# A change to a kernel

A Trainium2 kernel in raw Bass. Each change is traced through the code before it is run; then its result is given, and at the end why.

## The inputs

From the reference program:

~~~python
D_MODEL = 1024
BATCH = 1
SEQ = 512
DEPTH = 2
N_MIXERS = 2
HEAD_DIM = 128
N_MAIN_HEADS = 12
N_MEM_HEADS = 4
N_MEM = 256
INNER = (N_MAIN_HEADS + N_MEM_HEADS) * HEAD_DIM
MAIN_W = N_MAIN_HEADS * HEAD_DIM
MEM_W = N_MEM_HEADS * HEAD_DIM
RET_KEY_DIM = HEAD_DIM // 2
BLOCK_Q = 128
RET_CHUNK = 128
ROPE_BASE = 10000.0
EPS = 1e-6
NEG = -1e30
FOX_IN = 3 * MAIN_W + N_MAIN_HEADS + MEM_W + INNER
RET_IN = 2 * N_MAIN_HEADS * RET_KEY_DIM + MAIN_W + MEM_W + INNER
N_FOX = len(range(0, DEPTH, N_MIXERS))
N_RET = len(range(1, DEPTH, N_MIXERS))
DEPTH_2 = 1
GRID_W = 64
CTX_LEN = 256
D_HYENA = 512
D_GLA = D_MODEL - D_HYENA
GLA_HEADS = 4
GLA_DK = D_GLA // 2
GLA_DV = D_GLA
GLA_HEAD_DK = GLA_DK // GLA_HEADS
GLA_HEAD_DV = GLA_DV // GLA_HEADS
GATE_RANK = 16
GATE_NORMALIZER = 16.0
GLA_CHUNK = 64
SHORT_CONV = 3
FILTER_EMB = 33
FILTER_BANDS = (FILTER_EMB - 1) // 2
FILTER_HIDDEN = 64
FAST_DECAY_PCT = 0.3
SLOW_DECAY_PCT = 1.5
DECAY_TARGET = 1e-2
D_FF = 4 * D_MODEL
def setup_inputs(seed=0):
    out = dict(first_inputs(seed))
    for name, value in second_inputs(seed + 1).items():
        if name != "x":
            out[name + "_2"] = value
    return out
def setup_inputs(seed=0):
    import zlib
    import numpy as np
    out = dict(_drawn_inputs(seed))
    spreads = {}
    factors = {'mem_norm_g': 8.0,
     'ctx_2': 3.322,
     'c_ctx_2': 4.573,
     'conv_b_2': 4.389,
     'gk_w_fwd_2': 3.048,
     'gk_b_fwd_2': 8.0,
     'gk_w_bwd_2': 4.036,
     'gk_b_bwd_2': 8.0,
     'gla_norm_2': 8.0,
     'norm_mlp_2': 3.795}
    for name, (base, spread) in spreads.items():
        noise = np.random.default_rng([zlib.crc32(name.encode()), seed]).standard_normal(out[name].shape)
        drawn = base * np.exp(spread * noise) if base else spread * noise
        out[name] = __import__('jax').numpy.asarray(drawn.astype(out[name].dtype))
    for name, factor in factors.items():
        out[name] = (out[name] * factor).astype(out[name].dtype)
    return out
~~~

## The kernel

This version passes the check below. Parts that the changes do not touch are left out, as marked.

~~~python
import math
from contextlib import ExitStack
import numpy as np
import concourse.bass as bass
from concourse import mybir
ALU = mybir.AluOpType
ACT = mybir.ActivationFunctionType
AX = mybir.AxisListType
F32 = mybir.dt.float32
F32R = mybir.dt.float32r
BF16 = mybir.dt.bfloat16
U32 = mybir.dt.uint32
KB = 1024
BASE = 16640
NRAW, NW = 5, 3
T = 512
# ... lines 17 to 31 left out
class Line:
    def __init__(self, count):
        self.count, self.work, self.seen = count, [], {}
    def wait(self, *marks):
        for c, v in marks:
            if self.seen.get(c, 0) < v:
                self.seen[c] = v
                self.work.append((None, c.sem, v))
    def quiet(self, f, *a, after=(), **k):
        self.wait(*after)
        self.work.append((f, a, k, None, 0))
    def do(self, f, *a, after=(), **k):
        self.wait(*after)
        self.count.n += 1
        self.work.append((f, a, k, self.count.sem, 1))
        return (self.count, self.count.n)
    def dma(self, f, dst, src, count, after=()):
        self.wait(*after)
        count.n += 16
        self.work.append((f, (dst, src), {}, count.sem, 16))
# ... lines 52 to 60 left out
class Tiles(list):
    def __init__(self):
        super().__init__()
        self.high = []
class Bank:
    def __init__(self, ap):
        self.ap, self.free = ap, ()
OUT2 = ((0, 0), (1, 0), (2, 0), (0, 1), (1, 1), (2, 1), (3, 0), (3, 1))
def weight_plan():
    plan = []
    def pair(w, k0, k1, cols):
        for k in range(k0, k1, 4):
            plan.append(("w", w, k, cols))
    def ada(i):
        plan.append(("ada", i // 8, i % 8, None))
# ... lines 76 to 78 left out
    plan.append(("f", "fox", 0, None))
# ... lines 80 to 83 left out
    for l, j in ((0, 2), (0, 3), (1, 0)):
        kv(l, j)
        ada(left.pop())
    pair("fox", 0, 8, (4876,))
    ada(left.pop())
    ada(left.pop())
    for l, j in ((1, 1), (1, 2)):
        kv(l, j)
        ada(left.pop())
    pair("fox", 0, 8, (5132 + 1792,))
    ada(left.pop())
    ada(left.pop())
    kv(1, 3)
    ada(left.pop())
    for p in range(6):
        for cols in (1536 + 256 * p, 256 * p, 3072 + 256 * p, 5132 + 256 * p):
            pair("fox", 0, 8, (cols,))
            ada(left.pop())
    for n in range(4):
        for k in (12, 0, 4, 8):
            pair("out0", k, k + 4, (256 * n,))
            if left:
                ada(left.pop())
# ... lines 107 to 116 left out
    plan.append(("g", "in2", 0, None))
# ... lines 118 to 121 left out
    def up(g):
        for n in range(4):
            pair("up", 0, 8, (1024 * g + 256 * n,))
# ... lines 125 to 127 left out
    up(0)
    for g in range(1, 4):
        up(g)
        down(g - 1)
    down(3)
    return plan
# ... lines 134 to 136 left out
def build(nc, a, out, stack):
    V, S, G, PE, SP = nc.vector, nc.scalar, nc.gpsimd, nc.tensor, nc.sync
    sems = []
    def count(name):
        c = Count(stack.enter_context(nc.semaphore(name)))
        sems.append(c)
        return c
    def at(name, shape, kb, dt=F32, extra=0):
        return nc.alloc_sbuf_tensor_at(name, shape, dt, offset=BASE + int(kb * KB) + extra)
# ... lines 146 to 154 left out
    raw = at("raw", [128, NRAW, 1024], 0)
    wh = at("wh", [128, NW, 1024], 20, F32R)
    wl = at("wl", [128, NW, 1024], 32, F32R)
    X = at("X", [128, 8, T], 44)
    HH = at("HH", [128, 8, T], 60, F32R)
    HL = at("HL", [128, 8, T], 76, F32R)
# ... lines 161 to 165 left out
    ones = at("ones", [128, 128], 164.5)
# ... lines 167 to 171 left out
    for n, w in (("eps", 8), ("sc", 8), ("scc", 8), ("mod", 48), ("modc", 16), ("gx", 8), ("gxc", 8), ("gx2", 8), ("gfx", 8),
# ... lines 173 to 176 left out
    eps, mod, modc = small["eps"], small["mod"], small["modc"]
# ... lines 178 to 180 left out
    def copy(dst, src, after=()):
        return act.do(S.activation, dst, src, ACT.Copy, after=after)
    def copy_scaled(dst, src, scale, after=()):
        return act.do(S.activation, dst, src, ACT.Copy, scale=scale, after=after)
    def afn(dst, src, f, after=(), **k):
        return act.do(S.activation, dst, src, f, after=after, **k)
    def tt(dst, x, y, op, after=()):
        return dve.do(V.tensor_tensor, dst, x, y, op, after=after)
    def ts(dst, x, s1, s2, op0, op1=None, after=()):
        if op1 is None:
            return dve.do(V.tensor_scalar, dst, x, s1, None, op0, after=after)
        return dve.do(V.tensor_scalar, dst, x, s1, s2, op0, op1, after=after)
    def stt(dst, x, s, y, op0, op1, after=()):
        return dve.do(V.scalar_tensor_tensor, out=dst, in0=x, scalar=s, in1=y, op0=op0, op1=op1, after=after)
    def vcopy(dst, src, after=()):
        return dve.do(V.tensor_copy, dst, src, after=after)
    def mm(dst, w, x, start, stop, after=(), mark=False):
        f = pe.do if mark else pe.quiet
        return f(PE.matmul, dst, w, x, start=start, stop=stop, skip_group_check=True, after=after)
    def tr(dst, x, after=(), mark=False):
        f = pe.do if mark else pe.quiet
        return f(PE.transpose, dst, x, ident[:, :], after=after)
    bank = [Bank(psum[:, i, :]) for i in range(8)]
    lot = [0]
    def halves(t, h_dst, l_dst, after, bias=None):
        return low_half(t, h_dst, l_dst, high_half(t, h_dst, after, bias), after, bias)
    def high_half(t, h_dst, after, bias=None):
        if bias is None:
            return copy(h_dst, t, after=after)
        return afn(h_dst, t, ACT.Identity, bias=bias, after=after)
    def low_half(t, h_dst, l_dst, m, after, bias=None):
        if bias is not None:
            return stt(l_dst, t, bias, h_dst.bitcast(F32), ALU.add, ALU.subtract, after=[m, *after])
        lot[0] += 1
        if lot[0] % 3:
            return pool.do(G.tensor_tensor, l_dst, t, h_dst.bitcast(F32), ALU.subtract, after=[m, *after])
        return tt(l_dst, t, h_dst.bitcast(F32), ALU.subtract, after=[m, *after])
    plan = weight_plan()
    raw_free = [[] for _ in range(NRAW)]
    w_free = [[] for _ in range(NW)]
    landed, ready = {}, {}
    st = {"split": 0, "raw": 0, "take": 0, "nsplit": 0}
    later = []
    ada_acc = [at("ada%d" % i, [128, 1024], o) for i, o in enumerate((140, 144, 201.5, 104))]
    ada_mark, ada_free = [None] * 4, [[], [], [], []]
    silu_c = []
    def load_raw():
        i = st["raw"]
        if i >= len(plan):
            return
        st["raw"] += 1
        s = i % NRAW
        landed[i] = sp.dma(SP.dma_start, raw[:, s, :], a["wst"][i], s_raw[s], after=raw_free[s])
    def ada_reduce(which, dst, bias, h):
        def go():
            b = bank[6 + h]
            for j in range(4):
                k = tr(b.ap[:, 128 * j:128 * j + 128], ada_acc[which][:, 512 * h + 128 * j:512 * h + 128 * j + 128],
                       after=[ada_mark[which], *b.free], mark=(j == 3))
            r = dve.do(V.tensor_reduce, dst[:, 4 * h:4 * h + 4],
                       b.ap.rearrange("p (j q) -> p j q", j=4), AX.X, ALU.add, after=[k])
            b.free = [r]
            ada_free[which] = [k]
            if h:
                ada_done.append(tt(dst, dst, bias, ALU.add, after=[r]))
        return go
    ada_done = []
    def ada(g, k, s, m):
        targets = [((0, 2, 0, 2, 2, 2)[g], small["sc"])] + ([((1, 3)[g], small["scc"])] if g < 2 else [])
        while k == 0 and g > 3 and later:
            later.pop(0)[1]()
        for w, c in targets:
            acc = ada_acc[w][:, :]
            if k == 0:
                m2 = ts(acc, raw[:, s, :], c[:, 0:1], None, ALU.mult, after=[m, *silu_c, *ada_free[w]])
            else:
                m2 = stt(acc, raw[:, s, :], c[:, k:k + 1], acc, ALU.mult, ALU.add, after=[m, ada_mark[w]])
            ada_mark[w] = m2
        raw_free[s] = [m2]
        if k == 7:
            for i, (w, _) in enumerate(targets):
# ... lines 262 to 267 stand in the diff
            return False
        st["split"] += 1
        s, m = i % NRAW, landed[i]
        kind = plan[i][0]
        if kind == "ada":
            ada(plan[i][1], plan[i][2], s, m)
            load_raw()
            return split_next()
        u = st["nsplit"]
        st["nsplit"] += 1
        q = u % NW
        m1 = copy(wh[:, q, :], raw[:, s, :], after=[m, *w_free[q]])
        if u < 73 or st.get("low"):
            m2 = tt(wl[:, q, :], raw[:, s, :], wh[:, q, :].bitcast(F32), ALU.subtract, after=[m1, *w_free[q]])
# ... lines 282 to 287 stand in the diff
    def take():
        u = st["take"]
        st["take"] += 1
        while st["nsplit"] <= u + 2 and split_next():
            pass
        while later and later[0][0] <= u:
            later.pop(0)[1]()
        return u % NW, ready[u]
    def release(q, m):
        w_free[q] = [m]
    def features(xh, xl, kts, n, first, last, after, banks, slot=None, by_k=False, hooks=None):
        q, (mh, ml) = slot or take()
        w = [wh[:, q, :].rearrange("p (k n) -> p k n", k=4), wl[:, q, :].rearrange("p (k n) -> p k n", k=4)]
        halved = isinstance(after, Tiles)
        if by_k:
            for k in range(4):
                kk = kts[k]
                for nt in range(2):
                    b, wa, wb = banks[nt], w[0][:, k, 128 * nt:128 * nt + 128], w[1][:, k, 128 * nt:128 * nt + 128]
                    s0 = first and k == 0
                    mm(b.ap[:, 0:n], wa, xh[:, kk, 0:n], s0, False, after=[mh, after.high[kk], *(b.free if s0 else ())])
                    mm(b.ap[:, 0:n], wb, xh[:, kk, 0:n], False, False, after=[ml])
                for nt in range(2):
                    b, wa = banks[nt], w[0][:, k, 128 * nt:128 * nt + 128]
                    e = mm(b.ap[:, 0:n], wa, xl[:, kk, 0:n], False, last and k == 3, mark=(k == 3), after=[after[kk]])
                    b.done = e
        for nt in range(0 if by_k else 2):
            b = banks[nt]
            for k in range(4):
                wa = w[0][:, k, 128 * nt:128 * nt + 128]
                kk = kts[k]
                s0 = first and k == 0
                af = [mh, *([after.high[kk]] if halved else after)] + (list(b.free) if s0 else [])
                mm(b.ap[:, 0:n], wa, xh[:, kk, 0:n], s0, False, after=af)
                mm(b.ap[:, 0:n], wa, xl[:, kk, 0:n], False, False, after=[after[kk]] if halved else ())
            if hooks:
                hooks.pop(0)()
# ... lines 325 to 327 left out
            banks[nt].done = e
            if nt == 1 and slot is None:
                release(q, e)
            if hooks:
                hooks.pop(0)()
        if by_k and slot is None:
            release(q, e)
    def tokens(xh, xl, nt_tok, kh, after, banks, slot=None):
        q, m = slot or take()
        w = [wh[:, q, :].rearrange("p (k n) -> p k n", k=4), wl[:, q, :].rearrange("p (k n) -> p k n", k=4)]
        for t in range(nt_tok):
            b = banks[t // 2]
            o = b.ap[:, 256 * (t % 2):256 * (t % 2) + 256]
            for k in range(4):
                kk = 4 * kh + k
                s0 = kh == 0 and k == 0
                af = [*m, *([after[kk]] if isinstance(after, Tiles) else after)] + (list(b.free) if s0 else [])
# ... lines 345 to 348 left out
            b.done = e
        return q, m, e
    def unit_f(xh, xl, n=T, after=(), banks=None, by_k=False, beside=None, hooks=None):
        banks = banks or bank[0:2]
        for kh in range(2):
            features(xh, xl, range(4 * kh, 4 * kh + 4), n, kh == 0, kh == 1, after, banks, by_k=by_k and (kh == 0 or by_k > 1), hooks=hooks)
            if kh == 0 and beside:
                beside()
# ... lines 357 to 367 left out
    def slot_128(q, m, w, xh, xl, n, after, b):
        for k in range(8):
            hi, lo = ([after.high[k]], [after[k]]) if after else ((), ())
# ... lines 371 to 373 left out
        b.done = e
# ... lines 375 to 377 left out
    R = at("R", [128, T], C0 + 38)
# ... lines 379 to 381 left out
    M = {}
    tfree = [[], []]
    turn = [0]
    def temp():
        turn[0] += 1
        i = turn[0] % 2
        return i, (T1, T2)[i], tfree[i]
    def add_square(t, n, first, after, acc=None, scale=1.0, name="acc"):
        acc = acc or ACC
        i, q, tf = temp()
        m = afn(q[:, 0:n], t, ACT.Square, after=[*after, *tf], scale=scale)
        if first:
            m = vcopy(acc[:, 0:n], q[:, 0:n], after=[m, *M.get(name + " free", [])])
        else:
            m = tt(acc[:, 0:n], acc[:, 0:n], q[:, 0:n], ALU.add, after=[m, M[name]])
        tfree[i] = [m]
        M[name] = m
    def last_square(t, after):
        i, q, tf = temp()
        M["last"] = i, q, afn(q[:, :], t, ACT.Square, after=[*after, *tf])
    def rstd(src, after, n, dim, dst, dst_free, b):
        last = M.pop("last", None)
        e = mm(b.ap[:, 0:n], ones[:, :], src, True, last is None, after=[*after, *b.free, M["cst"]], mark=True)
        if last:
            i, q, m = last
            e = mm(b.ap[:, 0:n], ones[:, :], q[:, 0:n], False, True, after=[m], mark=True)
            tfree[i] = [e]
        m = afn(dst, b.ap[:, 0:n], ACT.Ln, after=[e, M["eps"], *dst_free], scale=1.0 / dim, bias=eps[:, 0:1])
        b.free = [m]
        return e, afn(dst, dst, ACT.Exp, after=[m], scale=-0.5)
    def acc_rstd(n, free=(), b=bank[6]):
        e, m = rstd(ACC[:, 0:n], [M["acc"]], n, 1024, R[:, 0:n], [*M.get("R free", []), *free], b)
        M["acc free"] = [e]
        return m
    def normed(src, g, rm, n, xh, xl, after, bias=None, ks=range(8), before=None, scale=None):
        scale = scale or R
        ms, low = Tiles(), []
        def finish_low():
            i, *a = low.pop()
            if k < 2:
                lot[0] = 2
            ms.append(low_half(*a))
            tfree[i] = [ms[-1]]
        for k in ks:
            mb = [before(k)] if before else []
            i, t, tf = temp()
            m = stt(t[:, 0:n], src[:, k, 0:n], g(k), scale[:, 0:n], ALU.mult, ALU.mult, after=[rm, *tf, *after, *mb])
            b = None if bias is None else bias(k)
            mh = high_half(t[:, 0:n], xh[:, k, 0:n], [m, *after], b)
            ms.high.append(mh)
            if low:
                finish_low()
            low.append((i, t[:, 0:n], xh[:, k, 0:n], xl[:, k, 0:n], mh, [m, *after], b))
        if low:
            finish_low()
            M["R free"] = [m]
        return ms
# ... lines 439 to 444 left out
    m_xs = [sp.dma(SP.dma_start, X[:, 2 * i:2 * i + 2, :], a["xT"][:, 2 * i:2 * i + 2, :], s_x[i]) for i in range(4)]
# ... lines 446 to 448 left out
    m_cst = sp.dma(SP.dma_start, ones[:, :], a["cst"][:, 128:256], s_c[0])
# ... lines 450 to 457 left out
    def scaled_halves(src, g, k, xh, xl, ms, m_in, free=()):
        m = copy_scaled(xh[:, k, :], src[:, k, :], P(g, k), [m_in, m_par, *free])
        ms.high.append(m)
        ms.append(stt(xl[:, k, :], src[:, k, :], P(g, k), xh[:, k, :].bitcast(F32), ALU.mult, ALU.subtract, after=[m]))
    x_h, mem_h = Tiles(), Tiles()
    split_next()
    for k in range(8):
        scaled_halves(X, "g0", k, HH, HL, x_h, m_xs[k // 2])
    split_next()
    q, m, w = take_128()
    for k in range(8):
        add_square(X[:, k, :], T, k == 0, [m_xs[k // 2]])
    for k in range(8):
        scaled_halves(MX, "gm", k, MH, ML, mem_h, m_mem[k // 4])
    f_done = slot_128(q, m, w, HH, HL, T, x_h, bank[4])
    release(q, f_done)
    unit_f(HH, HL)
# ... lines 475 to 477 left out
    def scales(acc, name, n, dst, c, b, b2, free=()):
        e = mm(b.ap[:, 0:n], ones[:, :], acc[:, 0:n], True, True, after=[M[name], m_cst, *b.free], mark=True)
        w = n // 128
        for t in range(w):
            e2 = mm(b2.ap[:, t:t + 1], acc[:, 128 * t:128 * t + 128], ones[:, 0:1], t == 0, t == w - 1,
                    after=[*b2.free], mark=(t == w - 1))
        M[name + " free"] = [e2]
        m = afn(dst, b.ap[:, 0:n], ACT.Ln, after=[e, M["eps"], *free], scale=1.0 / 1024, bias=eps[:, 0:1])
        m2 = afn(rcol[:, c:c + w], b2.ap[:, 0:w], ACT.Ln, after=[e2], scale=1.0 / 1024, bias=eps[:, 0:1])
        b.free, b2.free = [m], [m2]
        return afn(dst, dst, ACT.Exp, after=[m], scale=-0.5), afn(rcol[:, c:c + w], rcol[:, c:c + w], ACT.Exp, after=[m2], scale=-0.5)
    M["kv", 0], M["kv", 1] = [], []
    def mem_keys(l, j, b, beside=None):
        for kh in range(2):
            q, (mh, ml) = take()
            w = [v[:, q, :].rearrange("p (k n) -> p k n", k=4) for v in (wh, wl)]
            for nt in range(2):
                o = b.ap[:, 256 * nt:256 * nt + 256]
                for k in range(4):
                    kk = 4 * kh + k
                    s0 = kh == 0 and k == 0
                    wa = w[0][:, k, 128 * nt:128 * nt + 128]
                    mm(o, wa, MH[:, kk, :], s0 and nt == 0, False, after=[mh, mem_h.high[kk], *(b.free if s0 else ())])
                    mm(o, wa, ML[:, kk, :], False, False, after=[mem_h[kk]])
# ... lines 502 to 507 left out
        def keep():
            m = tt(km[l][:, 2 * j:2 * j + 2, :], b.ap.rearrange("p (n t) -> p n t", n=2), RM[:, 0:1, :].to_broadcast([128, 2, 256]),
                   ALU.mult, after=[e, M["rm"]])
            b.free = [m]
            M["kv", l].append(m)
        return keep
    def mem_values(l, j, b):
        unit_t(MH, ML, 2, mem_h, [b])
        for t in range(2):
            m = copy_scaled(vm[l][:, t, 256 * j:256 * j + 256], b.ap[:, 256 * t:256 * t + 256], rcol[:, t:t + 1],
                            [b.done, M["rm col"]])
        b.free = [m]
        M["kv", l].append(m)
# ... lines 521 to 531 left out
    def gate_in(j, after, dst, r=None):
        i, t, tf = temp()
        if r is not None:
            m = tt(dst, bank[j].ap, r[0], ALU.mult, after=[bank[j].done, r[1], *after])
            bank[j].free = [m]
            m2 = afn(t[:, :], dst, ACT.Tanh, after=[m, *tf], scale=0.5)
            m = stt(dst, t[:, :], 1.0, dst, ALU.add, ALU.mult, after=[m2])
            tfree[i] = [m]
            return m
        m = afn(t[:, :], bank[j].ap, ACT.Tanh, after=[bank[j].done, *tf], scale=0.5)
        m = stt(dst, t[:, :], 1.0, bank[j].ap, ALU.add, ALU.mult, after=[m, *after])
        tfree[i] = [m]
        bank[j].free = [m]
        return m
    def store_v(after, r=None):
        es = []
        if r is not None:
            for t in range(4):
                es.append(copy_scaled(Vt[:, t, :], bank[t // 2].ap[:, 256 * (t % 2):256 * (t % 2) + 256], r[0][:, t:t + 1],
                                      [bank[t // 2].done, r[1], *after]))
# ... lines 552 to 554 left out
        for t in range(2):
            dst, src = Vt[:, 2 * t:2 * t + 2, :], bank[t].ap.rearrange("p (t n) -> p t n", t=2)
            f = copy if t == 0 else vcopy
            es.append(f(dst, src, after=[bank[t].done, *after]))
            bank[t].free = [es[-1]]
        M["v"] = es
    def attend(h, v, b):
# ... lines 562 to 566 left out
        M["o", h] = M["pt read"] = e
        M["v read"] = e
    def finish(tile, gate, gm, e, b):
        i, t, tf = temp()
        m = stt(t[:, :], b.ap, 0.5, gate, ALU.mult, ALU.mult, after=[e, *gm, *tf])
        b.free = [m]
        h = halves(t[:, :], OH[:, tile, :], OL[:, tile, :], [m])
        tfree[i] = [h]
        M["oh", tile] = h
        M["z read"] = m
# ... lines 577 to 579 left out
    def mem_begin(l, h):
        S4 = Sm.rearrange("p (i m) -> p i m", i=4)
        for i in range(4):
# ... lines 583 to 585 left out
            if i % 2:
                m = dve.do(V.tensor_reduce, mx[:, i - 1:i + 1], b.ap.rearrange("p (i m) -> p i m", i=2), AX.X, ALU.max,
                           after=[e, *M.get("mx free", [])])
        M["q read"] = e
        m = ts(nmx[:, 0:4], mx[:, 0:4], -1.0, None, ALU.mult, after=[m, *M.get("nmx free", [])])
        for i in range(4):
            b = bank[2 + i // 2]
            x = afn(S4[:, i, :], b.ap[:, 256 * (i % 2):256 * (i % 2) + 256], ACT.Exp, bias=nmx[:, i:i + 1],
                    accum_out=sm[:, i:i + 1], after=[m, *M.get("s read", []), *M.get("sm free", [])])
# ... lines 595 to 597 left out
    def mem_end(l, h):
# ... lines 599 to 601 left out
        for i in range(4):
            m2 = ts(S4[:, i, :], S4[:, i, :], rs[:, i:i + 1], None, ALU.mult, after=[m])
        M["s"] = m2
    def mem_turn(h):
        S4 = Sm.rearrange("p (i m) -> p i m", i=4)
        for j in range(2):
# ... lines 608 to 611 left out
            M["pt", j] = (copy, vcopy)[j](PT[:, T * j:T * j + T], b.ap, after=[e, *M.get("pt readers", [])])
            b.free = [M["pt", j]]
        M["s read"] = [e]
# ... lines 615 to 621 left out
    def project_out(l, steps):
        for n in range(4):
            for q, k in enumerate((12, 0, 4, 8)):
# ... lines 625 to 628 left out
            def add_up(j):
                t = 2 * n + j
                M["x", t] = tt(X[:, t, :], X[:, t, :], bank[j].ap, ALU.add, after=[bank[j].done, m_xs[t // 2]])
                bank[j].free = [M["x", t]]
                if l == 0:
                    scaled_halves(X, "g1", t, HH, HL, h1, M["x", t], [M["h read"]])
            def squares(t):
                add_square(X[:, t, :], T, t == 0, [M["x", t], *M["pt readers"]])
                if l == 1:
                    add_square(X[:, t, :], T, t == 0, [M["x", t], *M["pt readers"]], ACC2, P("gf", t), "acc2")
# ... lines 639 to 645 left out
    def store_q(j, scale, after, r=None):
        b = bank[j]
        if r is not None:
            M["q", j] = stt(Qt[:, j, :], b.ap, scale, r[0], ALU.mult, ALU.mult, after=[b.done, r[1], *after])
            b.free = [M["q", j]]
            return
        M["q", j] = afn(Qt[:, j, :], b.ap, ACT.Copy, after=[b.done, *after], scale=scale)
        b.free = [M["q", j]]
    Sm = Sc[:, 0:1024]
    def x_scale():
        M["rx"], M["rx col"] = scales(ACC, "acc", T, R[:, :], 2, bank[6], bank[7])
    keep0 = mem_keys(0, 0, bank[2], x_scale)
    RX, RXC = (R[:, :], M["rx"]), (rcol[:, 2:6], M["rx col"])
# ... lines 659 to 661 left out
    M["rm"], M["rm col"] = scales(ACC2, "accm", 256, RM[:, 0, :], 0, bank[6], bank[7])
    m = tt(CT[:, :], bank[4].ap, R[:, :], ALU.mult, after=[f_done, M["rx"]])
    bank[4].free = [m]
    m = afn(CB[:, :], CT[:, :], ACT.Abs, after=[m], bias=P("bf"))
    m2 = ts(CT[:, :], CT[:, :], P("bf"), 0.0, ALU.add, ALU.min, after=[m])
    m = afn(CB[:, :], CB[:, :], ACT.Exp, after=[m], scale=-1.0)
    keep0()
    keep1()
    for n, d in (("c", small["sc"]), ("cc", small["scc"])):
        m1 = afn(d[:, :], P(n, 0, 8), ACT.Tanh, after=[m_par], scale=0.5)
        m1 = ts(d[:, :], d[:, :], 1.0, 0.5, ALU.add, ALU.mult, after=[m1])
        silu_c.append(tt(d[:, :], d[:, :], P(n, 0, 8), ALU.mult, after=[m1, m_par]))
    vcopy(identb[:, :], ident[:, :], after=[m_cst])
    M["bf"] = vcopy(maskb[:, :], maskf[:, :])
    unit_f(HH, HL)
    m = afn(CB[:, :], CB[:, :], ACT.Ln, after=[m], bias=one)
# ... lines 678 to 682 left out
    m = tt(CB[:, :], CT[:, :], CB[:, :], ALU.subtract, after=[m, m2])
    m = dve.do(V.tensor_tensor_scan, CT[:, :], ones[:, 0:1].to_broadcast([128, T]), CB[:, :], 0.0, ALU.mult, ALU.add,
# ... lines 685 to 692 left out
    unit_f(HH, HL)
    for j in range(2):
        store_q(j, QSCALE, [M["q read"]], RX)
# ... lines 696 to 700 left out
    unit_f(HH, HL)
    for j in range(2):
        M["z", j] = gate_in(j, [M["z read"]], Zt[:, j, :], RX)
# ... lines 704 to 712 left out
    M["cq"] = vcopy(cq, bank[6].ap.rearrange("p (i c) -> p i c", i=4)[:, :, 0:12], after=[e])
    bank[6].free = [M["cq"]]
    M["ct"] = ts(CT[:, :], CT[:, :], -1.0, None, ALU.mult, after=[e])
# ... lines 716 to 725 left out
    def fox_begin(h):
        j = h % 2
        cb = M["cb"]
        done = {}
        for i in (3, 2, 0, 1):
# ... lines 731 to 734 left out
            done[i] = mm(o[:, 128 * i:n], identb[:, :], maskb[:, :], False, True, after=[M["bf"]], mark=True)
        M["q read"] = M["k read"] = done[1]
        done[2] = done[0]
        free = {2: [], 3: [], 4: []}
# ... lines 739 to 802 left out
        unit_f(HH, HL, beside=(lambda: fox_begin(11)) if p == 5 else None)
# ... lines 804 to 833 left out
    unit_f(HH, HL, T, h1, by_k=True, beside=ret_scale)
# ... lines 835 to 845 left out
    unit_f(HH, HL, beside=lambda: mem_attend(1, 0))
# ... lines 847 to 850 left out
    unit_f(HH, HL, beside=lambda: mem_attend(1, 1))
# ... lines 852 to 861 left out
        bank[0].free = [M["qx"]]
    def rotate(p):
# ... lines 864 to 866 left out
        bank[1].free = [mk]
# ... lines 868 to 873 left out
        i, t, tf = temp()
# ... lines 875 to 877 left out
        tfree[i] = [M["q"]]
        M["qx free"] = [M["q"]]
        i, t, tf = temp()
# ... lines 881 to 883 left out
        tfree[i] = [M["k"]]
# ... lines 885 to 934 left out
        unit_f(HH, HL, beside=(lambda: even_norm(p - 1)) if p else None)
# ... lines 936 to 945 left out
        unit_t(HH, HL, beside=(lambda: ret_rstd(2 * p - 1)) if p else None)
# ... lines 947 to 973 left out
        bank[2].free = [m]
# ... lines 975 to 981 left out
    def filter_taps(t):
# ... lines 983 to 987 left out
        bank[2].free, bank[3].free = [m0], [m1]
# ... lines 989 to 993 left out
        for d, y in enumerate((FA, A1)):
            i, q, tf = temp()
            m = afn(q[:, :], y[:, :], ACT.Square, after=[m1, m0, *tf])
            if t == 0 and d == 0:
                m = vcopy(EN[:, :], q[:, :], after=[m])
            else:
                m = tt(EN[:, :], EN[:, :], q[:, :], ALU.add, after=[m, M["en"]])
            M["en"] = m
            tfree[i] = [m]
        fs["hp"].append(m)
    chs = small["tq"][:, 0:4]
    def filter_norm():
        for c in range(4):
            e = mm(bank[4].ap[:, c:c + 1], EN[:, 128 * c:128 * c + 128], ones[:, 0:1], c == 0, c == 3,
                   after=[M["en"], *bank[4].free], mark=(c == 3))
        m = afn(chs, bank[4].ap[:, 0:4], ACT.Ln, after=[e], bias=eps[:, 0:1])
        bank[4].free = [m]
        m = afn(chs, chs, ACT.Exp, after=[m], scale=-0.5)
        M["chs"] = ts(chs, chs, 4.0 / 1024.0, None, ALU.mult, after=[m])
        fs["en"] = e
    FT, IT = at("FT", [128, 4, 2, 256], 124), at("IT", [128, 2, 2, T], 132)
    def load_dft():
        fs["ft"] = sp.dma(SP.dma_start, FT[:, :, :, :], a["dft"], s_c[4], after=[bank[1].done])
    def load_idft():
        fs["it"] = sp.dma(SP.dma_start, IT[:, :, :, :], a["idft"], s_c[8], after=[bank[1].done])
# ... lines 1019 to 1022 left out
    for i, at_step in enumerate(((1, 0), (1, 1), (1, 2))):
        steps[at_step] = [lambda i=i: filter_layer(i)]
    for i, at_step in enumerate(((2, 0), (2, 1), (2, 2), (3, 0))):
# ... lines 1026 to 1028 left out
    PEL = bank[1].done
# ... lines 1030 to 1035 left out
    gx, gxc, gx2, gfx = small["gx"], small["gxc"], small["gx2"], small["gfx"]
    m_gx = stt(gx[:, :], mod[:, 8:16], 1.0, P("gmix", 0, 8), ALU.add, ALU.mult, after=ada_done)
    stt(gx2[:, :], mod[:, 32:40], 1.0, P("gmlp", 0, 8), ALU.add, ALU.mult)
    tt(gfx[:, :], gx[:, :], P("gf", 0, 8), ALU.mult, after=[m_gx])
    M["gx"] = stt(gxc[:, :], modc[:, 8:16], 1.0, P("gmix", 0, 8), ALU.add, ALU.mult)
    def keep_spectrum(ft):
        for n in range(4):
            b = banks[ft][n]
            b.free = [(copy, vcopy)[n % 2](KS[:, 4 * ft + n, :], b.ap, after=[es[ft][n], PEL])]
            M["k", ft, n] = b.free[0]
    def phases(x_cos, x_sin, ft, after, banks, which=range(4)):
        es = []
        for n in which:
            x, cs, k0 = ((x_cos, 0, 0), (x_cos, 0, 2), (x_sin, 1, 0), (x_sin, 1, 2))[n]
            b = banks[n]
            for k in (k0, k0 + 1):
                e = mm(b.ap, FT[:, k, cs, 128 * ft:128 * ft + 128], x[:, k, :], k == k0, k == k0 + 1,
                       after=[m_ft, *after, *b.free], mark=(k == k0 + 1))
            es.append(e)
# ... lines 1055 to 1058 left out
    rm = acc_rstd(T)
    e2 = mm(bank[7].ap, ones[:, :], ACC2[:, :], True, True, after=[M["acc2"], *bank[7].free], mark=True)
    es[0] += phases(UR, US, 0, [m_hp[-1]], banks[0], (2, 3))
    i, t, tf = temp()
    m = tt(t[:, :], R[:, :], R[:, :], ALU.mult, after=[rm, *tf])
    m = tt(t[:, :], bank[7].ap, t[:, :], ALU.mult, after=[m, e2])
    bank[7].free, tfree[i] = [m], [m]
    R2 = at("R2", [128, T], C0 + 20)
    m = afn(R2[:, :], t[:, :], ACT.Ln, after=[m], scale=1.0 / 1024, bias=eps[:, 0:1])
    tfree[i] = [m]
    m = afn(R2[:, :], R2[:, :], ACT.Exp, after=[m], scale=-0.5)
    es.append(phases(UR, US, 1, [m_hp[-1]], banks[1]))
    keep_spectrum(0)
    rm2 = tt(R2[:, :], R2[:, :], R[:, :], ALU.mult, after=[m])
    x_done = M["x", 7]
    x_h = normed(X, lambda k: gfx[:, k:k + 1], rm2, T, HH, HL, [PEL, M["gx"]], lambda k: mod[:, k:k + 1], scale=R2)
    r2_read = M["R free"][0]
# ... lines 1076 to 1078 left out
    M["k", 0, 2] = vcopy(KS[0:1, 2, :], bank[4].ap[0:1, :], after=[e, M["k", 0, 2]])
    bank[4].free = [M["k", 0, 2]]
    k_done = e
    for k in range(8):
        M["x", k] = stt(X[:, k, :], X[:, k, :], P("gf", k), R[:, :], ALU.mult, ALU.mult, after=[rm, x_done, r2_read])
    M["R free"] = [M["x", 7]]
    def conv(j, c, dst, after):
        b3, d3 = (v.rearrange("p (r w) -> p r w", w=64) for v in (bank[j].ap, dst))
        m = afn(dst, bank[j].ap, ACT.Identity, after=[bank[j].done, *after], scale=P("cw", 12 + c), bias=P("cb", c))
        m = stt(d3[:, :, 1:64], b3[:, :, 0:63], P("cw", c), d3[:, :, 1:64], ALU.mult, ALU.add, after=[m])
        m = stt(d3[:, :, 0:63], b3[:, :, 1:64], P("cw", 24 + c), d3[:, :, 0:63], ALU.mult, ALU.add, after=[m])
        bank[j].free = [m]
        return m
    X0 = at("X0", [128, 4, T], 100)
    def turn_u(c, m):
# ... lines 1094 to 1097 left out
        M["uk", c] = (copy, vcopy)[c % 2](UK[:, :, 128 * c:128 * c + 128], b.ap.rearrange("p (k q) -> p k q", k=4),
                                          after=[e, k_done, r2_read])
        b.free = [M["uk", c]]
    x0, turns, x1_read = [], [], []
    for half in range(2):
        o = 2 - 2 * half
        unit_f(HH, HL, T, x_h, bank[o:o + 2], by_k=2 * (not half))
# ... lines 1105 to 1109 left out
        unit_f(HH, HL)
        for j in range(2):
            c = 2 * half + j
            i, t, tf = temp()
            m = conv(j, 8 + c, t[:, :], tf)
            m = tt(UT[:, c, :], t[:, :], X1[:, j, :], ALU.mult, after=[m, x1[j], en_read])
            tfree[i] = [m]
            turns.append(lambda c=c, m=m: turn_u(c, m))
# ... lines 1118 to 1123 left out
    unit_f(HH, HL, beside=both_turns)
# ... lines 1125 to 1129 left out
    def times(b, k, after, dst=None):
# ... lines 1131 to 1136 left out
    def product(ft, banks, es):
        ec, oc, ez, oz = zip(banks, es)
        kec, koc, kez, koz = (KS[:, 4 * ft + n, :] for n in range(4))
        ks = [M["k", ft, n] for n in range(4)]
        for n, op, parts in ((2, ALU.add, ((ec, kez), (ez, kec), (oc, koz), (oz, koc))),
                             (3, ALU.add, ((ec, koz), (ez, koc), (oc, kez), (oz, kec))),
                             (0, ALU.subtract, ((ec, kec), (oc, koc), (ez, kez), (oz, koz))),
                             (1, ALU.subtract, ((ec, koc), (oc, kec), (ez, koz), (oz, kez)))):
            y = Y[:, 4 * ft + n, :]
            _, _, m0 = times(parts[0][0][0], parts[0][1], [parts[0][0][1], *ks, k_done], y)
            n1, t1, m1 = times(parts[1][0][0], parts[1][1], [parts[1][0][1]])
            if n % 2:
                m0 = pool.do(G.tensor_tensor, y, y, t1, ALU.add, after=[m0, m1, *pool_seen])
                pool_seen[:] = [m0]
            else:
                m0 = tt(y, y, t1, ALU.add, after=[m0, m1])
# ... lines 1153 to 1155 left out
            if ft == 0 and n == 0:
                m3 = tt(Y[0:1, 2, :], t2[0:1, :], t3[0:1, :], ALU.subtract, after=[m3, m2, M["y", 0, 2]])
                M["y", 0, 2] = m3
            m3 = tt(t2, t2, t3, ALU.add, after=[m2, m3])
            if ft == 0 and n == 1:
                m3 = M["y", 0, 3] = vcopy(Y[0:1, 3, :], t2[0:1, :], after=[m3, M["y", 0, 3]])
# ... lines 1162 to 1171 left out
    rm_c = acc_rstd(256, b=bank[4])
    product(0, banks[0], es)
    unit_f(HH, HL)
# ... lines 1175 to 1179 left out
    st["low"] = True
    unit_f(HH, HL, banks=og_banks)
    st["low"] = False
    ks_read = (dve.count, dve.count.n)
    CH, CL = at("CH", [128, 8, 256], 140, F32R), at("CL", [128, 8, 256], 148, F32R)
    c_h = normed(CX, lambda k: gxc[:, k:k + 1], rm_c, 256, CH, CL, [ks_read, M["gx"]], lambda k: modc[:, k:k + 1])
    cx_read = M["R free"][0]
    unit_f(HH, HL)
    YH, YL = at("YH", [128, 8, T], 92, F32R), at("YL", [128, 8, T], 108, F32R)
    inverse = []
    for c in range(4):
# ... lines 1191 to 1198 left out
        inverse.append(e)
    def hyena_out(c):
        b = bank[4 + c]
        i, t, tf = temp()
        m = afn(t[:, :].rearrange("p (n two) -> p two n", two=2), b.ap.rearrange("p (two n) -> p two n", two=2),
                ACT.Copy, after=[inverse[c], M["chs"], *tf], scale=chs[:, c:c + 1])
        b.free = [m]
        m = stt(t[:, :], UT[:, c, :], P("hb", c), t[:, :], ALU.mult, ALU.add, after=[m])
        m = tt(t[:, :], t[:, :], X0[:, c, :], ALU.mult, after=[m, *x0])
        tfree[i] = [halves(t[:, :], YH[:, c, :], YL[:, c, :], [m, cx_read])]
        M["yh", c] = tfree[i][0]
# ... lines 1210 to 1218 left out
    for j in range(2):
        m = act.do(S.activation, qT[:, j, :], bank[j].ap, ACT.Copy, scale=0.125, after=[bank[j].done])
        bank[j].free = [m]
# ... lines 1222 to 1230 left out
    slot_128(q, m, w, HH, HL, T, (), bank[4])
    e = slot_128(q, m, w, CH, CL, 256, c_h, bank[5])
    release(q, e)
    m = copy(GR[:, :], bank[4].ap, after=[bank[4].done, *wide])
    bank[4].free = [m]
    g1 = dve.do(V.memset, GR[32:33, :], 1.0, after=[m])
    m = copy(GC[:, :], bank[5].ap[:, 0:256], after=[e])
    bank[5].free = [m]
# ... lines 1239 to 1243 left out
    def both_gates(d):
        parts = ((bank[2], GR, 0, LG[:, d, 0:2, :], g1), (bank[3], GR, 2, LG[:, d, 2:4, :], g1), (bank[7], GC, 0, LC[:, d, :, :], g2))
        es, ts_, ms = [], [], []
        for b, src, t0, _, ready in parts:
# ... lines 1248 to 1250 left out
            es.append(e)
        for (b, *_), e in zip(parts, es):
            i, t, tf = temp() if len(ts_) < 2 else (None, T3, t3_free[0])
            ts_.append((i, t))
            ms.append(afn(t[:, :], b.ap, ACT.Abs, after=[e, *tf]))
        ms = [afn(t[:, :], t[:, :], ACT.Exp, after=[m], scale=-1.0) for (_, t), m in zip(ts_, ms)]
        ms = [afn(t[:, :], t[:, :], ACT.Ln, after=[m], bias=one) for (_, t), m in zip(ts_, ms)]
        for (b, _, _, dst, _), (i, t), m in zip(parts, ts_, ms):
            m = stt(dst.rearrange("p t n -> p (t n)"), b.ap, 0.0, t[:, :], ALU.min, ALU.subtract, after=[m, *wide])
# ... lines 1260 to 1262 left out
            else:
                tfree[i] = [m]
        M["lg"] = m
    def both(kh, fm, b_ctx):
        q, m = take()
        if fm:
            features(HH, HL, range(4 * kh, 4 * kh + 4), T, kh == 0, kh == 1, (), bank[0:2], (q, m))
        else:
            tokens(HH, HL, 4, kh, (), bank[0:2], (q, m))
# ... lines 1272 to 1275 left out
    for j in range(2):
        M["kT", j] = (copy, vcopy)[j](kT[:, j, :], bank[j].ap, after=[bank[j].done])
        bank[j].free = [M["kT", j]]
    M["kc"] = copy(KC[:, :, :], bank[4].ap.rearrange("p (t n) -> p t n", t=2), after=[bank[4].done, *wide])
    bank[4].free = [M["kc"]]
# ... lines 1281 to 1287 left out
    RH = [R, at("RH", [128, T], 84)]
    KEC = [at("KEC%d" % d, [128, 2, 128], C0 + 28 + d) for d in range(2)]
    EM = [at("EM%d" % n, [128, T], o) for n, o in enumerate((160, 162, 86, 88))]
# ... lines 1291 to 1303 left out
    def gla_ends(i, d):
# ... lines 1305 to 1310 left out
        m = afn(x[:, :], b.ap, ACT.Exp, after=[e, *xf], scale=0.0625)
        b.free = [m]
# ... lines 1313 to 1315 left out
    def gla_context(i):
# ... lines 1317 to 1319 left out
        for d, seq in enumerate((((0, 4, 0), (0, None, 1), (1, 4, 1)), ((0, 5, 0), (1, 5, 1), (1, None, 0)))):
            for n, (t, mk, s) in enumerate(seq):
                o = 256 * d + 128 * t
                e = mm(b.ap[:, o:o + 128], MS[:, mk, :] if mk else ones[:, :], LC[:, d, s, hc], d == 0 and n == 0,
                       d == 1 and n == 2, after=[M["lg"], m_ms, *b.free], mark=(n == 2))
            es.append(e)
        for d in range(2):
            x = KEC[d][:, :, :]
            m = afn(x, b.ap[:, 256 * d:256 * d + 256].rearrange("p (t n) -> p t n", t=2), ACT.Exp,
                    after=[es[1], *kec_free[d]], scale=0.0625)
            M["kec", d] = tt(x, x, KC[:, :, hc], ALU.mult, after=[m, M["kc"]])
        b.free = [m]
    def gla_decays(i, d, b, dead=()):
# ... lines 1333 to 1336 left out
        M["ep", i, d] = afn(EP[i][d][:, :], b.ap, ACT.Exp, after=[e, *dead], scale=0.0625)
        n, x, xf = em(i)
        m = afn(x[:, :], b.ap, ACT.Exp, after=[e, *xf], scale=-0.0625)
        b.free = [m]
# ... lines 1341 to 1346 left out
    def gla_start(i):
        for d in range(2):
# ... lines 1349 to 1353 left out
            ss[d, 0] = vcopy(SS[d][:, 0, :], b.ap[:, 0:256], after=[e, *ss_free])
            b.free = [ss[d, 0]]
    def gla_step(i, n):
# ... lines 1357 to 1362 left out
        for d in range(2):
            last = 64 * (n if d == 0 else 7 - n) + (63 if d == 0 else 0)
            ss[d, n + 1] = stt(SS[d][:, n + 1, :], SS[d][:, n, :], EP[i][d][:, last:last + 1], bank[6 + d].ap[:, 0:256],
                               ALU.mult, ALU.add, after=[e[1], ss[d, n], M["ep", i, d]])
# ... lines 1367 to 1381 left out
    def gla_within(i, d, h, first, last):
        head, b = 2 * i + h, bank[4 + h]
        for t in range(4):
            c = slice(128 * t, 128 * t + 128)
            e = mm(b.ap[:, c], VV[:, t, 128 * head:128 * head + 128], AT[i][d][h][:, c], first and t == 0, last and t == 3,
                   after=[M["at", i, d, h], *vs[i], *(b.free if first else ())], mark=(t == 3))
        M["o", h] = e
    def gla_across(i, first):
        for n in range(8):
            for d in range(2):
                c = n if d == 0 else 7 - n
                for h in range(2):
                    r, b = slice(64 * h, 64 * h + 64), bank[4 + h]
                    e = mm(b.ap[:, 64 * c:64 * c + 64], SS[d][r, n, 128 * h:128 * h + 128], QG[i][d][r, 64 * c:64 * c + 64],
                           first and n == 0 and d == 0, not first and n == 7 and d == 1,
                           after=[ss[d, n], *(b.free if first else ())], mark=(n == 7 and d == 1))
        M["o", 0] = M["o", 1] = e
        ss_free[:] = [e]
    def gla_square(h):
        it, t, tf = temp()
        M["gsq", h] = it, t, afn(t[:, :], bank[4 + h].ap, ACT.Square, after=[M["o", h], *tf])
    def gla_rstd(banks):
        for h in range(2):
            it, t, m = M["gsq", h]
            M["gr", h] = mm(banks[h].ap, ones[:, :], t[:, :], True, True, after=[m, *banks[h].free], mark=True)
            tfree[it] = [M["gr", h]]
        for h in range(2):
            m = afn(RH[h][:, :], banks[h].ap, ACT.Ln, after=[M["gr", h], *rh_free[h]], scale=1.0 / 128, bias=eps[:, 0:1])
            banks[h].free = [m]
        for h in range(2):
            M["gr", h] = afn(RH[h][:, :], RH[h][:, :], ACT.Exp, after=[m], scale=-0.5)
    def gla_norm(i, h):
        head, b = 2 * i + h, bank[4 + h]
        m = stt(RH[h][:, :], RH[h][:, :], P("gn"), OG[:, head, :], ALU.mult, ALU.mult, after=[M["gr", h], M["og", head]])
        it, t, tf = temp()
        m = stt(t[:, :], b.ap, 0.5, RH[h][:, :], ALU.mult, ALU.mult, after=[m, *tf])
        b.free = rh_free[h] = [m]
        y_h.high.append(copy(YH[:, 4 + head, :], t[:, :], after=[m]))
        M["gy", h] = it, t
    def gla_low(i, h):
        head = 2 * i + h
        it, t = M["gy", h]
        y_h.append(tt(YL[:, 4 + head, :], t[:, :], YH[:, 4 + head, :].bitcast(F32), ALU.subtract, after=[y_h.high[4 + head]]))
        tfree[it] = [y_h[-1]]
    y_h = Tiles()
    for c in range(4):
        y_h.high.append(M["yh", c])
        y_h.append(M["yh", c])
    rh_free = [M["R free"], []]
    OUT_BANKS = (bank[0:2], bank[6:8], bank[2:4], bank[0:2])
    def out2(n, kh, hooks=None):
        features(YH, YL, range(4 * kh, 4 * kh + 4), T, kh == 0, kh == 1, y_h, OUT_BANKS[n], hooks=hooks)
    def out2_keep(n):
        for j in range(2):
            t, b = 2 * n + j, OUT_BANKS[n][j]
            m = stt(X[:, t, :], b.ap, mod[:, 16 + t:17 + t], X[:, t, :], ALU.mult, ALU.add, after=[b.done])
            b.free = [m]
            M["x", t] = m
            if t == 7:
# ... lines 1441 to 1446 stand in the diff
            vs[half].append((copy, vcopy)[j](VV[:, 2 * j:2 * j + 2, cols], bank[j].ap.rearrange("p (t n) -> p t n", t=2),
                                             after=[bank[j].done, *wide]))
            bank[j].free = [vs[half][j]]
        M["vc", half] = copy(VC[:, :, cols], bank[4].ap.rearrange("p (t n) -> p t n", t=2), after=[bank[4].done, *wide])
        bank[4].free = [M["vc", half]]
    both(0, False, bank[4])
    both(1, False, bank[4])
    for j in range(2):
        b = bank[5 + j]
        for k in range(4):
            e = tr(b.ap[:, 128 * k:128 * k + 128], kT[:, j, 128 * k:128 * k + 128],
                   after=[M["kT", j], *b.free], mark=(k == 3))
        M["kk", j] = (copy, vcopy)[j](KK[:, :, 128 * j:128 * j + 128], b.ap.rearrange("p (k q) -> p k q", k=4),
                                      after=[e, x0_read])
        b.free = [M["kk", j]]
    keep_values(0)
    both_gates(1)
    kec_free[0] = kec_free[1] = t3_free[0]
    both(0, False, bank[4])
    for d in range(2):
        gla_ends(0, d)
    gla_context(0)
    for d in range(2):
        gla_decays(0, d, bank[(2, 5)[d]])
    for d in range(2):
        gla_scale(0, d)
    both(1, False, bank[4])
    ss_free[:] = [bank[4].done]
    keep_values(1)
    gla_start(0)
    unit_f(HH, HL, hooks=[lambda n=n: gla_step(0, n) for n in range(7)])
    h_dead = bank[1].done
# ... lines 1479 to 1498 left out
    gla_rstd(bank[2:4])
    def start_second():
        gla_start(1)
    def step_0():
        gla_step(1, 0)
        gla_norm(0, 0)
    def step_1():
        gla_step(1, 1)
        gla_low(0, 0)
        gla_norm(0, 1)
    def step_2():
        gla_step(1, 2)
        gla_low(0, 1)
    out2(0, 0, [start_second, step_0, step_1, step_2])
    gla_scores(1, 1, bank[2:4])
    for n, (d, h) in zip(range(3, 7), ((0, 0), (0, 1), (1, 0), (1, 1))):
        gla_step(1, n)
        gla_within(1, d, h, d == 0, False)
    gla_across(1, False)
    for h in range(2):
        gla_square(h)
    out2(1, 0, [lambda: None, lambda: gla_rstd(bank[2:4]), lambda: None, lambda: None])
    out2(2, 0)
    gla_norm(1, 0)
    gla_low(1, 0)
    gla_norm(1, 1)
    gla_low(1, 1)
    for n, kh in OUT2[3:]:
        out2(n, kh)
# ... lines 1528 to 1549 stand in the diff
                features(FHI[g % 2], FLO[g % 2], range(4 * kh, 4 * kh + 4), T, kh == 0, kh == 1,
                         [M["f", g, k] for k in range(4 * kh, 4 * kh + 4)], bank[0:2])
            for j in range(2):
                t = 2 * n + j
                m = stt(X[:, t, :], bank[j].ap, mod[:, 40 + t:41 + t], X[:, t, :], ALU.mult, ALU.add,
                        after=[bank[j].done, M["x", t]])
                bank[j].free = [m]
                M["x", t] = m
                if g == 3 and t == 7:
                    last_square(X[:, t, :], [m])
                elif g == 3:
                    add_square(X[:, t, :], T, t == 0, [m, *(M["acc free"] if t == 0 else ())])
        f_free[g % 2] = [bank[1].done]
    up(0)
    for g in range(1, 4):
        up(g)
        down(g - 1)
    down(3)
    rm = acc_rstd(T)
    for k in range(8):
        m = stt(X[:, k, :], X[:, k, :], P("gfin", k), R[:, :], ALU.mult, ALU.mult, after=[rm, M["x", 7]])
        stored = sp.dma(SP.dma_start, out[:, k, :], X[:, k, :], s_out, after=[m])
    sp.wait(stored)
    with nc.Block() as block:
        @block.tensor
        def _(eng):
            pe.replay(eng)
        @block.vector
        def _(eng):
            dve.replay(eng)
# ... lines 1580 to 1588 left out
def constants():
# ... lines 1590 to 1624 left out
    return dict(dft=dft, idft=idft, fz=fz, masks=masks, dec=dec, rot=rot, cst=np.concatenate([ident, np.ones((128, 128), np.float32), mask], 1))
def layout(x):
# ... lines 1627 to 1652 left out
    mats = {"fox": fox, "ret": n["ret_w_in"][0], "kv0": n["w_mem_kv"][0], "kv1": n["w_mem_kv"][1],
            "out0": n["w_out"][0], "out1": n["w_out"][1], "in2": n["w_in_2"][0], "out2": n["w_out_2"][0],
            "up": n["w_mlp1_2"][0], "down": n["w_mlp2_2"][0]}
    plan = weight_plan()
    wst = np.empty((len(plan), 128, 1024), f32)
    for i, (kind, w, k, cols) in enumerate(plan):
# ... lines 1659 to 1662 left out
        elif kind == "ada":
# ... lines 1664 to 1693 left out
~~~

## The check

Each version is built for the chip and then run in the instruction-level simulator with its race detector on. The run must end, and the outputs must be finite and agree with the reference within bounds. A version can fail by a data race, a semaphore race, a deadlock, NaN or inf, wrong values, a read of memory that it has not written, or a refusal by the build. The simulator fills memory that was never written with NaN and refuses most reads of bytes that still belong to an earlier tile.

## Change 1, to the kernel above

~~~diff
--- before.py
+++ after.py
@@ -262,6 +262,17 @@
                 d = (mod, modc)[i][:, 8 * g:8 * g + 8]
                 for h in range(2):
                     later.append((st["take"] + 5 + 2 * i + h, ada_reduce(w, d, P("bada", 8 * g, 8), h)))
+    FIRST_UP = [i for i, w in enumerate(w for w in plan if w[0] != "ada") if w[1] == "up"][0]
+    WA = at("WA", [128, 256], 140)
+    def shift_sum(s, k0, m):
+        for c in range(4):
+            x, sh = raw[:, s, 256 * c:256 * c + 256], mod[:, 24 + k0 + c:25 + k0 + c]
+            if k0 + c == 0:
+                m = ts(WA[:, :], x, sh, None, ALU.mult, after=[m])
+            else:
+                m = stt(WA[:, :], x, sh, WA[:, :], ALU.mult, ALU.add, after=[m, M["wa"]])
+            M["wa"] = m
+        return m
     def split_next():
         i = st["split"]
         if i >= len(plan):
@@ -282,6 +293,8 @@
         else:
             m2 = pool.do(G.tensor_tensor, wl[:, q, :], raw[:, s, :], wh[:, q, :].bitcast(F32), ALU.subtract, after=[m1])
         raw_free[s] = [m2]
+        if FIRST_UP <= u < FIRST_UP + 2:
+            raw_free[s].append(shift_sum(s, 4 * (u - FIRST_UP), m))
         ready[u] = m1, m2
         load_raw()
         return True
@@ -1441,6 +1454,10 @@
                 last_square(X[:, t, :], [m])
             else:
                 add_square(X[:, t, :], T, t == 0, [m, *(M["acc free"] if t == 0 else ())])
+            mh = copy_scaled(HH[:, t, :], X[:, t, :], gx2[:, t:t + 1], [m])
+            x_s.high.append(mh)
+            x_s.append(stt(HL[:, t, :], X[:, t, :], gx2[:, t:t + 1], HH[:, t, :].bitcast(F32), ALU.mult, ALU.subtract, after=[mh]))
+    x_s = Tiles()
     def keep_values(half):
         cols = slice(256 * half, 256 * half + 256)
         for j in range(2):
@@ -1528,22 +1545,54 @@
         if kh:
             out2_keep(n)
     y_dead = bank[1].done
-    rm = acc_rstd(T)
-    x_h = normed(X, lambda k: gx2[:, k:k + 1], rm, T, HH, HL, [M["x", 7], y_dead], lambda k: mod[:, 24 + k:25 + k])
+    E = [at("E%d" % j, [128, T], 142 + 2 * j) for j in range(2)]
+    SH = at("SH", [128, 2], 141)
+    first = {}
+    def first_scale():
+        first["rm"] = acc_rstd(T)
+    def first_shift():
+        b = bank[7]
+        for j in range(2):
+            e = mm(b.ap[:, j:j + 1], WA[:, 128 * j:128 * j + 128], ones[:, 0:1], j == 0, j == 1, after=[M["wa"], *b.free], mark=(j == 1))
+        first["sh"] = vcopy(SH[:, :], b.ap[:, 0:2], after=[e])
+        b.free = [first["sh"]]
+        first["low read"] = bank[4].done, bank[5].done
+    unit_f(HH, HL, T, x_s, bank[4:6], hooks=[lambda: None, first_scale, lambda: None, first_shift])
+    rm = first["rm"]
+    first["read"] = bank[4].done, bank[5].done
+    def norm_half(ks, read):
+        return normed(X, lambda k: gx2[:, k:k + 1], rm, T, HH, HL, [*first[read]], lambda k: mod[:, 24 + k:25 + k], ks=ks)
+    n_lo = norm_half(range(0, 4), "low read")
+    e_m = []
+    for j in range(2):
+        m = tt(E[j][:, :], bank[4 + j].ap, R[:, :], ALU.mult, after=[bank[4 + j].done, rm])
+        bank[4 + j].free = [m]
+        e_m.append(afn(E[j][:, :], E[j][:, :], ACT.Relu, after=[m, first["sh"]], bias=SH[:, j:j + 1]))
+    n_hi = norm_half(range(4, 8), "read")
+    x_h = Tiles()
+    x_h += [*n_lo, *n_hi]
+    x_h.high += n_lo.high + n_hi.high
     FHI = [at("FHI%d" % g, [128, 8, T], 92 + 32 * g, F32R) for g in range(2)]
     FLO = [at("FLO%d" % g, [128, 8, T], 108 + 32 * g, F32R) for g in range(2)]
     f_free = [[y_dead], [y_dead]]
     def up(g):
         for n in range(4):
-            unit_f(HH, HL, T, x_h)
+            u = 4 * g + n
+            bs = (bank[4:6], bank[2:4])[u] if u < 2 else bank[0:2]
+            if u:
+                unit_f(HH, HL, T, x_h, bs, by_k=2 if u == 1 else False)
             for j in range(2):
-                i, t, tf = temp()
-                m = afn(t[:, :], bank[j].ap, ACT.Relu, after=[bank[j].done, *tf])
-                bank[j].free = [m]
+                k = 2 * n + j
+                if u == 0:
+                    t, m = E[j], e_m[j]
+                else:
+                    i, t, tf = temp()
+                    m = afn(t[:, :], bs[j].ap, ACT.Relu, after=[bs[j].done, *tf])
+                    bs[j].free = [m]
                 m = tt(t[:, :], t[:, :], t[:, :], ALU.mult, after=[m])
-                k = 2 * n + j
                 M["f", g, k] = halves(t[:, :], FHI[g % 2][:, k, :], FLO[g % 2][:, k, :], [m, *f_free[g % 2]])
-                tfree[i] = [M["f", g, k]]
+                if u:
+                    tfree[i] = [M["f", g, k]]
     def down(g):
         for n in range(4):
             for kh in range(2):
~~~

### Trace

1. Hunks in the diff's order.
 - `FIRST_UP`, `WA` (1 KB at 140 KB) and `shift_sum` (DVE, reads `raw` and `mod[:, 24:32]`) are added.
 - `split_next` calls `shift_sum` for two units and adds its mark to `raw_free[s]`.
 - `out2_keep` writes `HH`/`HL` per tile t, unnormalised, with marks in `x_s`.
 - The up-front `acc_rstd` and `normed` give way to one `unit_f` over `x_s` into banks 4 and 5. Its hooks use banks 6 and 7. `E` (142 to 146 KB) and `SH` (141 KB) are new, and `normed` runs in two halves.
 - `up` takes u=0 from `E`, u=1 in banks 2 and 3 by k, and the rest in banks 0 and 1.

2. Is `FIRST_UP` the right unit number? It enumerates plan entries with `w[0] != "ada"`, and `nsplit` counts exactly those. `up(0)` starts with `pair("up", 0, 8, (0,))`, so units FIRST_UP and FIRST_UP+1 hold k=0..3 and k=4..7 of columns 0 to 255. `4 * (u - FIRST_UP)` gives 0 and 4. The slice `256 * c` matches the `(k n)` layout with n=256. The indices agree.

3. When is `WA` written? `take` for u loops `while st["nsplit"] <= u + 2`, so unit FIRST_UP is split at the take of FIRST_UP-2. The eight `OUT2` units precede it, so that is `(3, 0)`, and FIRST_UP+1 is split at `(3, 1)`. In DVE order the first `ts` follows `out2_keep(2)`, whose stt waits `after=[b.done]` of `out2(2, 1)`. That matmul waits for `y_h` tiles 4 to 7, made by the last `gla_norm`/`gla_low`. Earlier residents at 140, such as `CH`, `CL` and `ada0`, have had their PE readers finished by then; the Trainium skill's TensorE page says matmuls start and complete in program order. `YH`/`YL` span 92 to 124 KB and do not touch 140. Any GLA buffer in left-out lines feeds that same chain, and `FLO[1]` already took these bytes afterwards.

4. Does `WA` accumulate soundly? First trip: `ts`, after the landing mark. Later: `after=[m, M["wa"]]`, including k0=4, c=0, where `m` is the second landing. Each in-place update waits for the last, so the same-engine hazard on the Vector engine is met by a wait. `mod` was read on DVE after `ada_done`, which that Line has seen. `raw_free[s].append(...)` precedes `load_raw()`, so the slot's next DMA waits for the extra reader too.

5. Could `HH`/`HL` be overwritten early? `RH[1]` lies at 84 KB and `EM[2]`, `EM[3]` at 86 and 88, all inside `HL` (76 to 92). The first write comes from `out2_keep(0)`: `copy_scaled(HH[:, t, :], ..., [m])`, with `m` after `out2(0, 1)`. That unit needs all of `y_h`, hence `gla_norm(1, 1)` and every earlier GLA product. `out2` itself reads only `YH`/`YL`. The mark order is t=0..7 because the kh=1 entries come n=0,1,2,3, so `x_s[kk]` indexes properly. `gx2` is read by ACT after a later DVE mark, so it has been written.

6. The held temp: `last_square` at t=7 leaves `M["last"]` owning one slot until `rstd`. Does anything call `temp()` in between? `copy_scaled` and the low stt do not, and neither does the first half of `unit_f` up to the second hook. `first_scale` then consumes it, so the square survives.

7. Hooks: `features` pops one after the high-weight matmuls and one after the low-weight matmuls of each nt. With four hooks, kh=0 uses them all: nothing, `first_scale`, nothing, `first_shift`. In kh=1 `if hooks` is false. At `first_shift`, `banks[nt].done = e` has run for both nt, so `first["low read"]` covers kh=0's reads of tiles 0 to 3. The line producing e is left out, but `release(q, e)` relies on that mark. `M["wa"]` is then the final one (k0=4, c=3).

8. PSUM in the hooks. Bank 6 and bank 7 were `OUT_BANKS[1]`, and `out2_keep(1)` set their `free`. In bank 7, j=0 starts and j=1 does not, on disjoint columns: the first clears the bits and the second overwrites, as the PSUM page of the Trainium skill describes. Banks 4 and 5 are accumulating meanwhile but are different banks. Banks 4 and 5 were freed by `gla_norm(1, h)`, banks 2 and 3 by `out2_keep(2)`, and banks 0 and 1 by `out2_keep(3)`.

9. Arithmetic: unit 0 gives W·(x·gx2); `E` multiplies by `R`, per token and identical on all partitions, and Relu adds `SH`. `SH[p, j]` is the partition sum of `WA[:, 128j+p]`, that is W·shift. This equals the old normalised form. The `SH` bias is a [128, 1] SBUF operand, legal for the activation, and the `E` multiply has one PSUM input.

10. Overwriting `HH` with normalised values: `norm_half(range(0, 4), "low read")` has stt, high and low all waiting on the kh=0 reads; tiles 4 to 7 wait for `first["read"]`, the kh=1 marks. The removed waits were `M["x", 7]` and `y_dead`. The first is reached through `rm`, which follows the PE sum that waits on the square of tile 7. The second precedes `low read` on PE. `x_h += [...]` keeps a `Tiles`, with `high` extended to eight entries, as the by-k path requires.

11. `E`, `SH` and `WA` lie under `FLO[1]` (140 to 156 KB), written in `up(1)`. Is a pool read of `E` ordered before that? Units 1 to 3 use six temps, and each reuse waits for `tfree`, including later pool marks, before the Relu that leads to the write. ACT's `SH` read precedes ACT's own high halves, which the low writes wait on. PE's `WA` read precedes up(1)'s matmuls. So the reuse is ordered.

12. A cycle? PE in kh=0 needs x_s, `M["acc"]`, the square and `M["wa"]`, all queued earlier. ACT's copy for FIRST_UP+3 waits `w_free` from kh=0, and sits on ACT after `R`'s Exp, which needs only the PE sum in the middle of kh=0. PE at that point needs nothing later from ACT. SP's extra wait is on a DVE chain that waits for landed DMAs and its own earlier writes, behind DVE work queued earlier. No loop appears.

13. Weighing: no fault found. The riskiest access is the early write of `HH`/`HL` over the GLA overlays, closed by `after=[b.done]` in `out2_keep`; the next is the half overwrite, closed by `first["low read"]`. The residual doubt lies in left-out buffer placements. The forecast is that the version should pass.

Verdict before the run: it passes the check (chance of passing: 85 in 100).

### Result

The version passed the check. It also gave the right result on a Trainium2 chip.

## Why change 1 passed

A near version failed with a data race:

~~~text
RaceCondition: Single-core race (core 0)
READ(WA_85) without proper synchronization with prior op WRITE(WA_85) which is DVE instruction #1085, but this READ is only synchronized with DVE instructions through #1084.
Prior Instruction I-10967 : DVE TensorScalarPtr wait:S[s_dve]>=1084 out=[dt.float32@WA_85_set:[[256, 128], [1, 256]]] in=[dt.float32@raw_49_set+768:[[5120, 128], [1, 256]], dt.float32@mod_69_set+27:[[48, 128], [1, 1]], dt.float32@WA_85_set:[[256, 128], [1, 256]]] op0=AluOpType.mult reverse0=False op1=AluOpType.add reverse1=False apply_transpose=False is_tensor_scalar_addr=False is_scalar_tensor_tensor=True is_tensor_tensor_scan=False negate_second_output=False  update:S[s_dve]++1
[cut]
~~~

From that version to this one:

~~~diff
--- before.py
+++ after.py
@@ -271,6 +271,6 @@
                 m = ts(WA[:, :], x, sh, None, ALU.mult, after=[m])
             else:
-                m = stt(WA[:, :], x, sh, WA[:, :], ALU.mult, ALU.add, after=[m])
-        M["wa"] = m
+                m = stt(WA[:, :], x, sh, WA[:, :], ALU.mult, ALU.add, after=[m, M["wa"]])
+            M["wa"] = m
         return m
     def split_next():
~~~

The easiest place to break is the accumulation in `WA` across the two calls of `shift_sum`. The deciding rule is in the Trainium skill's VectorE page, and the message enforces it: one Vector instruction reading what an earlier one wrote needs a wait or an explicit drain, since the DRAIN after every op does not order them.

In the passing version `after=[m, M["wa"]]`, with `M["wa"] = m` inside the loop, makes each update wait for the previous write. This matters where `k0` goes from 0 to 4: the `m` passed in is then only the second unit's landing mark.

In the near version `after=[m]` chained c=1 to c=3 through the returned mark, but at k0=4, c=0 it waited for the DMA alone. The message's writer fits: `raw_49_set+768` is slot 0, c=3, and `mod_69_set+27` is 24+0+3, so #1085 is the last write of the first call. It waited for `s_dve` 1084, exactly what the reader is said to have seen. The reader's text is cut; it is likely the k0=4, c=0 `stt`. Setting `M["wa"]` after the loop would still have given `first_shift` the last mark; the missing piece was the wait across calls.

The trace in hindsight. Step 4 decided it: it named k0=4, c=0, where `m` is the second landing, and the wait that closes it. The final step ranked the `HH`/`HL` overlay first, though the near fault lay in step 4's place.

False, step 3: "Earlier residents at 140, such as `CH`, `CL`": `CL` starts at 148, beyond `E`'s end at 146. False, step 5: "That unit needs all of `y_h`": `out2(0, 1)` waits for entries 4 to 7; 0 to 3 belong to `out2(0, 0)`. Neither changes the result.

Steps 3 and 7 leaned partly on left-out lines (other residents of 140; the line producing `e`). The passing runs settle those doubts for the inputs run.

To carry over. When a change accumulates in place on VectorE over several calls of a helper, check that the first update of each later call waits for the previous call's last write, and not only for its newly landed input.
